# A change to a kernel

A Trainium2 kernel in raw Bass. Each change is traced through the code before it is run; then its result is given, and at the end why.

## The inputs

From the reference program:

~~~python
D_MODEL = 1024
BATCH = 1
SEQ = 1024
DEPTH = 1
D_MIX = D_MODEL
S5_WIDTH = D_MIX // 2
S5_GROUP = 16
S5_GROUPS = S5_WIDTH // S5_GROUP
S5_STATE = 64
ML_WIDTH = D_MIX - S5_WIDTH
ML_HEADS = 4
ML_HEAD_DIM = ML_WIDTH // ML_HEADS
ML_CHUNK = 64
CONV_WIDTH = 4
D_IN = S5_WIDTH + 4 * ML_WIDTH + 2 * ML_HEADS
N_EXPERTS = 32
TOP_K = 4
D_FF = D_MODEL
SWIGLU_LIMIT = 7.0
SWIGLU_ALPHA = 1.702
MOE_BLOCK = 128
RMS_EPS = 1e-5
LN_EPS = 1e-6
kernel_name = "hymba_s5_mlstm_moe_block"
~~~

The reference program's inputs, by name, type and shape:

~~~text
x: float32 [1, 1024, 1024]
norm_mix_g: float32 [1, 1024]
w_in: float32 [1, 1024, 2568]
s5_log_dt: float32 [1, 32]
s5_a_re: float32 [1, 32, 64]
s5_a_im: float32 [1, 32, 64]
s5_b_re: float32 [1, 32, 64, 16]
s5_b_im: float32 [1, 32, 64, 16]
s5_c_re: float32 [1, 32, 16, 64]
s5_c_im: float32 [1, 32, 16, 64]
s5_d: float32 [1, 512]
s5_w_glu: float32 [1, 512, 512]
s5_b_glu: float32 [1, 512]
ml_conv_w: float32 [1, 4, 1024]
ml_conv_b: float32 [1, 1024]
ml_b_gates: float32 [1, 8]
ml_norm_g: float32 [1, 512]
w_out: float32 [1, 1024, 1024]
norm_ffn_g: float32 [1, 1024]
w_router: float32 [1, 1024, 32]
b_router: float32 [1, 32]
w_up: float32 [1, 32, 1024, 2048]
b_up: float32 [1, 32, 2048]
w_down: float32 [1, 32, 1024, 1024]
b_down: float32 [1, 32, 1024]
norm_final_g: float32 [1024]
~~~

## The kernel

This version passes the check below. Parts that the changes do not touch are left out, as marked.

~~~python
from contextlib import ExitStack
import math
import concourse.bass as bass
from concourse import mybir
F32 = mybir.dt.float32
F32R = mybir.dt.float32r
BF16 = mybir.dt.bfloat16
U32 = mybir.dt.uint32
I32 = mybir.dt.int32
ALU = mybir.AluOpType
ACT = mybir.ActivationFunctionType
AX = mybir.AxisListType
# ... lines 13 to 17 left out
E = 32
# ... lines 19 to 29 left out
CHUNKS = 12
# ... lines 31 to 40 left out
GROUPS, GP, GN = 32, 16, 64
# ... lines 42 to 51 left out
QUAD = 4
QUADS = GROUPS // QUAD
# ... lines 54 to 56 left out
COS_AT = W3_COLS
SIN_AT = COS_AT + 512
V_AT = SIN_AT + 512
VB_AT = V_AT + 512
TAB_COLS = VB_AT + 512
# ... lines 62 to 68 left out
    def sem(name):
        sems.append(nc.alloc_semaphore(prefix + name))
        return sems[-1]
# ... lines 72 to 77 left out
def keep_tiles(nc, ctx):
    def sb(name, shape, dt):
        return ctx.enter_context(nc.sbuf_tensor("keep_" + name, shape, dt))
    return {
        "places": sb("places", [P, E * COLS + 1, 2], U32),
        "plan": sb("plan", [1, E], I32),
# ... lines 84 to 99 left out
def project(nc, p, u_dram, tabs, lags, rhos, gates_dram, mix):
    with ExitStack() as ctx:
        sb, ps, sem = allocators(nc, ctx, "pr_")
# ... lines 103 to 152 left out
        ring = [late_x[:, i * 512:(i + 1) * 512] for i in range(3)]
# ... lines 154 to 166 left out
        turned = sem("turned")
        t_hi = sem("t_hi")
        t_free = sem("t_free")
# ... lines 170 to 172 left out
        unit_ready = sem("unit_ready")
        unit_read = sem("unit_read")
        conv_step = sem("conv_step")
        silu_sig = sem("silu_sig")
        u_out = [sem(f"u_out{i}") for i in range(2)]
        pads_set = sem("pads_set")
        params_in, c_in, b_in, d_in = sem("params_in"), sem("c_in"), sem("b_in"), sem("d_in")
        dt_set, p_turned, rev_done, act_done, dve = (sem("dt_set"), sem("p_turned"), sem("rev_done"), sem("act_done"),
                                                     sem("dve"))
        e_done, w_ready, w3_done, k_ready, k7_set = sem("e_done"), sem("w_ready"), sem("w3_done"), sem("k_ready"), sem("k7_set")
        w3_out = [sem(f"w3_out{i}") for i in range(2)]
# ... lines 184 to 189 stand in the diff
        row_consts = sem("row_consts")
        ends_turned, ends_copied, carried_set = sem("ends_turned"), sem("ends_copied"), sem("carried_set")
        carried_spread, m_in_set = sem("carried_spread"), sem("m_in_set")
        rows_set, cols_ready, cols_set = sem("rows_set"), sem("cols_ready"), sem("cols_set")
        loc_set = sem("loc_set")
        late_raw = raw[:, 1, :, :].rearrange("p k n -> p (k n)")
        gate_rows = late_raw[0:HC, 0:2 * CH].rearrange("k (g t) -> k g t", g=2)
        b_rows = late_raw[0:HC, 2 * CH:5 * CH].rearrange("k (r t) -> k r t", r=3)
        zeros = late_raw[0:HC, 5 * CH:6 * CH]
        ones = late_raw[0:1, 6 * CH:7 * CH]
        chunk_ends = late_raw[0:1, 7 * CH:7 * CH + 2 * HC].rearrange("a (r k) -> a r k", r=2)
# ... lines 201 to 211 left out
        for n, (what, _, i) in enumerate(pieces):
# ... lines 213 to 216 left out
            elif what == "v":
# ... lines 218 to 221 left out
        FIRST = TILES * 2
# ... lines 223 to 230 left out
        TABLES_V = 2 * QUADS
        x_t = p["x"][0].rearrange("(j p) d -> p j d", p=P)
        w_in = p["w_in"][0].rearrange("(k p) n -> p k n", p=P)
        with nc.Block() as block:
# ... lines 235 to 244 left out
            def _(sp):
                for j in range(TT):
                    if j >= XB:
                        sp.wait_ge(turned, 2 * (j - XB + 1))
# ... lines 249 to 267 left out
                            sp.dma_start(gates_dram[g], gates[:, g, :]).then_inc(gates_out, 16)
                    sp.wait_ge(lo_done, n - PRAW + 1)
                    load_piece(sp, n)
                    if n == PRAW + 1:
                        with nc.allow_non_contiguous_dma(reason="64-byte runs"):
                            for which, tile in enumerate((in1, in2)):
                                names = ("s5_b_re", "s5_b_im") if which == 0 else ("s5_b_im", "s5_b_re")
                                for half in range(2):
                                    sp.dma_start(tile[GN * half:GN * (half + 1), :, :],
                                                 p[names[half]][0].rearrange("g n p -> n g p")).then_inc(b_in, 16)
                        sp.dma_start(K7, p["s5_d"][0:1, :].rearrange("a (g q) -> a g q", q=GP).to_broadcast([P, GROUPS, GP])).then_inc(d_in, 16)
                sp.wait_ge(gates_out, 32)
# ... lines 280 to 285 stand in the diff
                    pool.dma_start(conv_w[:, :, :], p["ml_conv_w"][0].rearrange("w (c p) -> p w c", p=P)).then_inc(small_in, 16)
                    pool.dma_start(conv_b[:, :], p["ml_conv_b"][0].rearrange("(c p) -> p c", p=P)).then_inc(small_in, 16)
                    pool.dma_start(b_gates[:, :], p["ml_b_gates"][0].rearrange("(g h) -> h g", h=HEADS)).then_inc(small_in, 16)
                pool.memset(neg_half[:, :], -0.5).then_inc(consts_set, 1)
                pool.memset(ident[:, :], 0.0).then_inc(consts_set, 1)
                pool.memset(at_end[:, :], 0.0).then_inc(consts_set, 1)
                for c in range(2 * HEADS):
                    pool.memset(mix["qk"][:, c, 0:CONV - 1], 0.0).then_inc(pads_set, 1)
                pool.wait_ge(consts_set, 3)
                pool.affine_select(out=ident[:, :], in_=ident[:, :], compare_op=ALU.not_equal, fill=1.0, base=0,
                                   pattern=[[-1, P]], channel_multiplier=1).then_inc(consts_set, 1)
# ... lines 297 to 312 left out
                for q in range(QUADS):
                    pool.wait_ge(w3_done, q + 1)
                    pool.dma_start(tabs[q][:, 0:W3_COLS], W3[q % 2].rearrange("p g n -> p (g n)")).then_inc(w3_out[q % 2], 16)
                pool.wait_ge(k7_set, 1)
                pool.dma_start(lags, K7.rearrange("p g q -> p (g q)")).then_inc(k7_out, 16)
                def store_table(n, q, at):
                    pool.wait_ge(table_set, n + 1)
                    pool.dma_start(tabs[q][:, at:at + 512], ring[n % 3]).then_inc(table_out[n % 3], 16)
                for q in range(QUADS):
                    store_table(2 * q, q, V_AT)
                    store_table(2 * q + 1, q, VB_AT)
                pool.wait_ge(lo_done, len(pieces) - 1)
                pool.memset(zeros, 0.0).then_inc(row_consts, 1)
                pool.memset(ones, 1.0).then_inc(row_consts, 1)
                pool.memset(carried, 0.0).then_inc(row_consts, 1)
# ... lines 328 to 343 stand in the diff
                def hi(n):
                    cols = GCOL if pieces[n][0] == "gates" else PC
                    act.wait_ge(raw_full[n % PRAW], 16 * (n // PRAW + 1))
                    if pieces[n][0] == "gates":
                        act.wait_ge(f_gates_in, 16)
                    if n >= 2:
                        act.wait_ge(piece_used, n - 1)
                    nc.scalar.copy(w_hi[:, n % 2, :, 0:cols], raw[:, n % PRAW, :, 0:cols]).then_inc(hi_done, 1)
                def square(j):
                    act.wait_ge(x_in[j % XB], 16 * (j // XB + 1))
                    if j:
                        act.wait_ge(squared, j)
                    nc.scalar.activation(work[:, :], x_tile(j), ACT.Square, accum_out=sumsq[:, j:j + 1]).then_inc(squared, 1)
                def turned_in(j):
                    for half in range(2):
                        act.wait_ge(turned, 2 * j + half + 1)
                        nc.scalar.copy(h_hi[:, 4 * half:4 * half + 4, j * P:(j + 1) * P],
                                       ps_t[half][:, :].rearrange("p (k t) -> p k t", k=4)).then_inc(t_hi, 1)
                def read(m):
# ... lines 363 to 368 left out
                    elif what == "gates":
# ... lines 370 to 375 left out
                    elif what == "u":
# ... lines 377 to 380 left out
                    elif what == "v":
                        if i == 0 and part == 0:
                            act.wait_ge(table_set, TABLES_V)
# ... lines 384 to 386 left out
                    else:
                        if i == 0 and part == 0:
                            act.wait_ge(w3_out[0], 16 * QUADS // 2)
                            act.wait_ge(w3_out[1], 16 * QUADS // 2)
# ... lines 391 to 413 left out
                for m in range(FIRST, len(units)):
# ... lines 415 to 430 left out
                    if 0 <= m - QUAD_AT - 1 < QUADS:
# ... lines 432 to 453 left out
            def _(pe):
                def turn(j):
                    pe.wait_ge(scaled, j + 1)
                    for half in range(2):
                        if j:
                            pe.wait_ge(t_free, 2 * j + half - 1)
# ... lines 460 to 462 left out
                        mm.then_inc(turned, 1)
# ... lines 464 to 488 left out
                for quarter in range(2):
                    for m in range(FIRST):
                        n, _, i, _ = units[m]
                        if m == 0:
                            pe.wait_ge(t_free, 2 * 2 * (quarter + 1))
# ... lines 494 to 505 left out
                        elif m < 2:
                            turn(2 + m)
                for m, (n, what, i, part) in enumerate(units):
                    if m < FIRST:
                        continue
                    if m == FIRST:
                        pe.wait_ge(t_free, 2 * TT)
# ... lines 513 to 534 left out
                    if m == last_unit[n]:
                        pe.wait_ge(unit_ready, m + 1)
                        pe.sem_inc(piece_used, 1)
                    if m == FIRST + 1:
                        turn_params()
                    if 0 <= m - QUAD_AT < QUADS:
# ... lines 541 to 557 left out
            def _(v):
# ... lines 559 to 574 left out
                for j in range(TT):
                    if j + 1 < TT and j != 1:
                        norm(j + 1)
                    for half in range(2):
                        v.wait_ge(t_hi, 2 * j + half + 1)
                        v.tensor_tensor(h_lo[:, 4 * half:4 * half + 4, j * P:(j + 1) * P],
                                        ps_t[half][:, :].rearrange("p (k t) -> p k t", k=4),
                                        h_hi[:, 4 * half:4 * half + 4, j * P:(j + 1) * P].bitcast(F32),
                                        ALU.subtract).then_inc(t_free, 1)
# ... lines 584 to 696 left out
                    if q >= 2:
                        v.wait_ge(k_ready, q - 1)
                    link(v.tensor_tensor(E_in[q % 2], over_steps(Bbar, q), over_channels(rev_re, q), ALU.mult))
                    link(v.tensor_tensor(E_tmp, over_steps(Bswap, q), over_channels(rev_im, q), ALU.mult))
                    v.tensor_tensor(E_in[q % 2], E_in[q % 2], E_tmp, ALU.add).then_inc(e_done, 1)
                def lags_read():
                    v.wait_ge(d_in, 16)
                    link(v.tensor_tensor(K7, K7, at_end[:, :].unsqueeze(1).to_broadcast([P, GROUPS, GP]), ALU.mult))
                    v.wait_ge(k_ready, QUADS)
                    v.tensor_tensor(K7, K7, ps_k[:, :].rearrange("p (g q) -> p g q", g=GROUPS), ALU.add).then_inc(k7_set, 1)
                def table(n, shape, a, b, c, d, op):
# ... lines 708 to 714 stand in the diff
                    v.tensor_tensor(to, to, tmp, op).then_inc(table_set, 1)
                def out_tables(q):
                    table(2 * q, shape, over_steps(Cc, q), over_channels(pow_re[:, :, 1:], q),
                          over_steps(Cs, q), over_channels(pow_im[:, :, 1:], q), ALU.subtract)
                    table(2 * q + 1, shape, over_steps(Cs, q), over_channels(signed_re, q),
                          over_steps(Cc, q), over_channels(signed_im, q), ALU.add)
                def fine_and_coarse_turns():
                    half_a = tab_tmp[:, 0:256].rearrange("p (g j) -> p g j", g=GROUPS)
                    half_b = tab_tmp[:, 256:512].rearrange("p (g j) -> p g j", g=GROUPS)
                    link(v.tensor_copy(cj[:, :, 0], cos8))
                    link(v.tensor_scalar(sj[:, :, 0], sin8, neg_sgn[:, 0:1], None, ALU.mult))
# ... lines 726 to 744 left out
                def turn_tables(q):
# ... lines 746 to 749 left out
                    table(TABLES_V + 2 * q, turn_shape, coarse(ci), fine(cj), coarse(si), fine(sj), ALU.subtract)
                    table(TABLES_V + 2 * q + 1, turn_shape, coarse(si), fine(cj), coarse(ci), fine(sj), ALU.add)
# ... lines 752 to 789 left out
                for q in range(2, QUADS - 1):
                    out_tables(q)
                lo(9)
                out_tables(QUADS - 1)
# ... lines 794 to 819 left out
                for q in range(QUADS):
# ... lines 821 to 826 left out
    sb, ps, sem = allocators(nc, ctx, "st_")
# ... lines 828 to 838 left out
def mlstm(nc, p, u_dram, tabs, lags, rhos, mix, st):
    with ExitStack() as ctx:
        sb, ps, sem = allocators(nc, ctx, "mlstm_")
# ... lines 842 to 894 left out
        with nc.Block() as block:
            @block.sync
            def _(sp):
# ... lines 898 to 903 left out
                for q in range(TAB_RING):
                    sp.dma_start(st["tab"][:, q, :], tabs[q]).then_inc(st["tab_in"][q], 16)
# ... lines 906 to 1120 left out
def s5(nc, p, g_dram, tabs, mix, st):
    with ExitStack() as ctx:
        sb, ps, sem = allocators(nc, ctx, "s5_")
# ... lines 1124 to 1160 left out
        with nc.Block() as block:
            @block.sync
            def _(sp):
                def load_tab(q):
                    sp.wait_ge(y_ready, q - RING + 1)
                    sp.dma_start(tab[:, q % RING, :], tabs[q]).then_inc(tab_in[q % RING], 16)
# ... lines 1167 to 1197 left out
            def _(pe):
# ... lines 1199 to 1222 left out
                for q in range(QUADS):
                    if q + 1 < QUADS:
# ... lines 1225 to 1231 left out
                pe.wait_ge(s_read, QUADS)
# ... lines 1233 to 1245 left out
            def _(act):
# ... lines 1247 to 1262 left out
                for q in range(QUADS):
                    if q + 1 < QUADS:
# ... lines 1265 to 1274 left out
            def _(v):
# ... lines 1276 to 1280 left out
                def states(q):
                    at = q % 2
                    cos, sin = part(q, COS_AT), part(q, SIN_AT)
# ... lines 1284 to 1312 left out
                for q in range(QUADS):
# ... lines 1314 to 1319 left out
                gelu(QUADS - 2)
                cubed(QUADS - 1)
                gelu(QUADS - 1)
# ... lines 1323 to 1330 left out
def project_out_route(nc, p, h3_dram, t_dram, table, mix, keep):
    with ExitStack() as ctx:
        sb, ps, sem = allocators(nc, ctx, "por_")
# ... lines 1334 to 1423 left out
        turned, tT_set, logits_ready = sem("turned"), sem("tT_set"), sem("logits_ready")
# ... lines 1425 to 1441 left out
        with nc.Block() as block:
# ... lines 1443 to 1525 left out
            def _(act):
# ... lines 1527 to 1529 left out
                def turned_in(j):
                    for half in range(2):
                        act.wait_ge(turned, 2 * j + half + 1)
# ... lines 1533 to 1572 left out
            def _(pe):
# ... lines 1574 to 1578 left out
                def turn(j):
# ... lines 1580 to 1583 left out
                    for half in range(2):
# ... lines 1585 to 1589 left out
                        mm.then_inc(turned, 1)
# ... lines 1591 to 1672 left out
            def _(v):
# ... lines 1674 to 1692 left out
                def norm(j):
                    v.wait_ge(rstd_set, j + 1)
                    v.wait_ge(gain_in, 16)
                    if j >= 2:
                        v.wait_ge(normed_out[j % 2], 16 * (j // 2))
                        v.wait_ge(turned, 2 * (j - 1))
# ... lines 1699 to 1747 left out
                def plan():
# ... lines 1749 to 1758 left out
                    link(v.scalar_tensor_tensor(keep["plan"][:, :], over[:, :], -3.0, plan_c[:, :], ALU.mult, ALU.add))
# ... lines 1760 to 1805 left out
                plan()
# ... lines 1807 to 1809 left out
def experts(nc, p, t_dram, h3_dram, keep, out):
    with ExitStack() as ctx:
        sb, ps, sem = allocators(nc, ctx, "ex_")
# ... lines 1813 to 1851 left out
        chunk_used = sem("chunk_used")
        t_full = sem("t_full")
        t_hi = sem("t_hi")
        t_free = sem("t_free")
# ... lines 1856 to 1901 left out
            return raw[:, j // 2 - 2, j % 2 * 2:j % 2 * 2 + 2, :].rearrange("p a n -> p (a n)")
        w_up, w_down = p["w_up"][0], p["w_down"][0]
        def piece(e, j):
            if j < 8:
                w, half, rows = w_up, (j // 2) % 2 * F + (j // 4) * 512, (j % 2) * 4
            else:
                w, half, rows = w_down, (j % 2) * 512, (j // 2 - 4) * 4
            src = w[bass.ds(e, 1), rows * P:(rows + 4) * P, half:half + 512]
            return src.rearrange("a (k p) n -> p (a k) n", p=P)
        MAIN = E
        FILLS, FIRST = 8, 2
# ... lines 1913 to 1919 stand in the diff
            return 2 * (blocks if kind is ALONE else blocks - 1) + half * blocks
        def next_turn_no(blocks):
            return 4 * blocks - 2
        def count_of(kind, blocks, i):
            return 1 if i < turns(kind, blocks) - 1 else FILLS - i
        def turned(n, kind, blocks, i):
            return n * FILLS + (FIRST + (i + 1 if i < turns(kind, blocks) - 1 else FILLS))
        def g_bank(half, b, blocks):
            return ps_g[half if blocks == 1 else b]
        def l_bank(half, b, blocks):
            return ps_l[half if blocks == 1 else b]
# ... lines 1931 to 1935 left out
            return half if blocks == 1 else b
        def passes(eng, e, body):
            plan = eng.value_load(keep["plan"][0:1, bass.ds(e, 1)], min_val=1, max_val=8 * 2 * E + 7)
            n = eng.snap(plan >> 3)
            with eng.If((plan & 1) > 0):
                body(n, e, 2, plan)
            with eng.If((plan & 4) > 0):
                body(n, e, 2, plan, AHEAD, True)
            with eng.If((plan & 2) > 0):
                body(n + (plan & 1), e, 1, plan)
        def passes_of_pe(eng, e, body):
# ... lines 1947 to 1955 stand in the diff
            e = LAST_E
            plan = eng.value_load(keep["plan"][0:1, e:e + 1], min_val=1, max_val=8 * 2 * E + 7)
            n = eng.snap(plan >> 3)
            with eng.If((plan & 1) > 0):
                with eng.If((plan & 2) > 0):
                    body(n, e, 2, plan, AHEAD)
                with eng.Else():
                    body(n, e, 2, plan, LAST)
            with eng.If((plan & 2) > 0):
                body(n + (plan & 1), e, 1, plan, LAST)
        def more_items(eng, body, end=None, most=None):
            if most is None:
                most = eng.value_load(keep["most"][0:1, 0:1], min_val=0, max_val=T)
            with eng.If(most > SLOTS):
                for w in range(1, WAVES):
                    with eng.Fori(0, E) as e:
                        at = (w - 1) * E
                        more = eng.value_load(keep["more"][0:1, bass.ds(e + at, 1)], min_val=0, max_val=1)
                        with eng.If(more > 0):
                            n = eng.value_load(keep["order"][0:1, bass.ds(e + at, 1)], min_val=E,
                                               max_val=2 * WAVES * E)
                            body(n, e, w, 2)
                            body(n + 1, e, w, 1)
                if end is not None:
                    end()
        with nc.Block() as block:
            @block.sync
            def _(sp):
                sp.dma_start(bias_rows[0:E, :], p["b_up"][0]).then_inc(bias_in, 16)
                sp.dma_start(bias_rows[E:2 * E, :], p["b_up"][0]).then_inc(bias_in, 16)
                def load(n, e, j):
                    sp.wait_ge(lo_done, n * CHUNKS + (j + 1))
# ... lines 1988 to 1993 left out
                def norm_all_but_last(n, blocks):
# ... lines 1995 to 1998 left out
                    for j in range(TT):
                        if j == 4:
                            sp.wait_ge(lo_done, n * CHUNKS + (LOW + RAW_USED))
# ... lines 2002 to 2006 left out
                    sp.sem_inc(rows_written, 1)
# ... lines 2008 to 2014 left out
                def one_pass(n, e, blocks, plan, kind=None, small=False):
                    for j in range(CHUNKS):
                        load(n, e, j)
                    if kind is LAST:
                        norm_all_but_last(n, blocks)
                with sp.Fori(0, E - 1) as e:
                    passes(sp, e, one_pass)
                last_passes(sp, one_pass)
                def later(n, e, w, blocks):
                    for j in range(CHUNKS):
# ... lines 2025 to 2027 left out
            def _(pool):
# ... lines 2029 to 2035 left out
                def pass_on(turn):
                    if turn is not None:
# ... lines 2038 to 2079 left out
                def last_pass(n, at, turn, blocks):
# ... lines 2081 to 2085 left out
                    pool.wait_ge(t_full, n * FILLS + (FIRST + 2 * (blocks - 1)))
# ... lines 2087 to 2115 left out
                def one_pass(n, e, blocks, plan, kind=AHEAD, small=False):
                    n = pool.snap(n)
                    own, after = e * COLS, e * COLS + COLS
                    if blocks == 2:
                        after = after - single_follows(e, plan) * (COLS - PAIR)
                    else:
                        own = own + (plan & 1) * PAIR
                    if kind is AHEAD:
                        pool.wait_ge(t_full, n * FILLS + (FIRST + 2 * (blocks - 1)))
                        for b in range(PAIR):
                            pool.wait_ge(x_full[b], n * 16 + 16)
                        pass_on(n * 4 + 2)
                        gather(n + 1, pool.snap(after), n * 4 + 3)
                    if kind is LAST:
                        last_pass(n, pool.snap(own), n * 4 + 2, blocks)
                    else:
                        scatter(n, pool.snap(own), n * 4 + 4, blocks)
# ... lines 2133 to 2140 left out
                with pool.Fori(0, E - 1) as e:
                    passes(pool, e, one_pass)
                most = pool.value_load(keep["most"][0:1, 0:1], min_val=0, max_val=T)
                plan = pool.value_load(keep["plan"][0:1, E - 1:E], min_val=1, max_val=8 * 2 * E + 7)
                last = pool.snap((plan >> 3) + ((plan >> 1) & (plan & 1)))
                last_passes(pool, one_pass)
                def later(n, e, w, blocks):
                    n = pool.snap(n)
                    pool.wait_ge(rows_written, 1)
                    at = e * COLS + (w * BLOCKS + (PAIR if blocks == 1 else 0))
                    pool.wait_ge(t_full, n * FILLS + FIRST)
# ... lines 2152 to 2159 left out
                def norm_again():
                    carry_on(2)
                    pool.wait_ge(carried, 2)
                    pool.sem_inc(all_added, 1)
# ... lines 2164 to 2169 left out
            def _(act):
                def hi(n, j, wait):
                    act.wait_ge(raw_full[j % RAW], n * (16 * CHUNKS // RAW) + 16 * (j // RAW + 1))
                    if wait:
                        act.wait_ge(chunk_used, n * CHUNKS + USED)
                    nc.scalar.copy(w_hi[:, j % SPLIT, :, :], raw[:, j % RAW, :, :]).then_inc(hi_done, 1)
                def hi_ahead(n, j):
                    act.wait_ge(raw_full[j % RAW], n * (16 * CHUNKS // RAW) + 16 * (j // RAW + 1))
                    act.wait_ge(chunk_used, n * CHUNKS + (USED + j - SPLIT + 1))
                    nc.scalar.copy(w_hi[:, j % SPLIT, :, :], raw[:, j % RAW, :, :]).then_inc(hi_done, 1)
                def x_high(n, kind, blocks, b, i, rows=P):
                    for half in range(2):
                        act.wait_ge(t_full, turned(n, kind, blocks, i + half))
                        nc.scalar.copy(x_hi[:, b, 4 * half:4 * half + 4, 0:rows],
                                       ps_t[half][:, :].rearrange("p (k t) -> p k t", k=4)[:, :, 0:rows]).then_inc(
                                           t_hi, count_of(kind, blocks, i + half))
                def h_high(n, kind, half, blocks, small):
                    for b in range(blocks):
                        rows = SMALL if small and b else P
                        i = h_turn_no(kind, half, blocks) + b
                        act.wait_ge(t_full, turned(n, kind, blocks, i))
                        nc.scalar.activation(h_hi[:, b, 4 * half:4 * half + 4, 0:rows],
                                             ps_t[i % 2][:, :].rearrange("p (k t) -> p k t", k=4)[:, :, 0:rows],
                                             ACT.Copy, scale=1.0 / ALPHA).then_inc(
                                           t_hi, count_of(kind, blocks, i))
                def silu(n, half, blocks, small):
                    act.wait_ge(chunk_used, n * CHUNKS + (USED + 4 * half + 2))
# ... lines 2197 to 2204 left out
                def under_out(n, j, bank):
                    act.wait_ge(chunk_used, n * CHUNKS + (USED + j + 1))
                    nc.scalar.copy(under[0:SMALL, j % 4 // 2 if j < 8 else j % 2, :], bank[SMALL:P, :]).then_inc(glu_done, 1)
                def y_out(n, j, read, blocks, small):
                    act.wait_ge(chunk_used, n * CHUNKS + (USED + j + 1))
# ... lines 2210 to 2231 left out
                def item(n, kind, blocks, small=False):
                    if kind is not ALONE:
                        for b in range(1, blocks):
                            x_high(n, kind, blocks, b, x_turn_no(kind, b), SMALL if small else P)
                        hi(n, SPLIT - 1, True)
                    for j in range(CHUNKS):
                        if small and j in (1, 5):
                            under_out(n, j, g_bank(j // 4, 1, blocks))
                        if small and j in (3, 7):
                            under_out(n, j, l_bank(j // 4, 1, blocks))
                        if small and j in (10, 11):
                            under_out(n, j, y_bank(j, 1, blocks))
                        if j in (1, 5):
                            silu(n, j // 4, blocks, small)
                        if j in (6, 8):
                            h_high(n, kind, j // 8, blocks, small)
                        if j == 10:
                            y_out(n, 10, y_a_read, blocks, small)
                        if j == 11:
                            y_out(n, 11, y_b_read, blocks, small)
                        if j + SPLIT < CHUNKS or (kind is AHEAD and j < CHUNKS - 1):
# ... lines 2253 to 2258 stand in the diff
                    if kind is LAST:
                        for b in range(blocks):
                            square_row(b)
                act.wait_ge(bias_in, 32)
                act.wait_ge(bias_plus, 1)
                nc.scalar.activation(warm[0:2 * E, :], bias_rows[0:2 * E, 0:1], ACT.Silu).then_inc(y_a_read, 1)
                nc.scalar.copy(warm2[0:2 * E, :], bias_rows[0:2 * E, 0:1]).then_inc(y_b_read, 1)
                hi(0, 0, False)
                for half in range(2):
                    act.wait_ge(t_full, half + 1)
                    nc.scalar.copy(x_hi[:, 0, 4 * half:4 * half + 4, :],
                                   ps_t[half][:, :].rearrange("p (k t) -> p k t", k=4)).then_inc(t_hi, 1)
# ... lines 2271 to 2273 left out
                def one_pass(n, e, blocks, plan, kind=AHEAD, small=False):
                    item(act.snap(n), kind, blocks, small)
                with act.Fori(0, E - 1) as e:
                    passes(act, e, one_pass)
                last_passes(act, one_pass)
                def later(n, e, w, blocks):
                    n = act.snap(n)
# ... lines 2281 to 2284 left out
                    item(n, ALONE, blocks)
# ... lines 2286 to 2290 left out
            def _(v):
                def lo(n, j):
                    v.wait_ge(hi_done, n * CHUNKS + (j + 1))
# ... lines 2294 to 2300 left out
                def x_low(n, kind, blocks, b, i, e=None, small=False):
                    for half in range(2):
                        if b and half:
                            choose_second(e, small)
                        v.wait_ge(t_hi, turned(n, kind, blocks, i + half))
                        rows = slice(4 * half, 4 * half + 4)
                        if small:
                            v.tensor_tensor(x_hi[:, b, rows, SMALL:P],
                                            ps_t[half][:, :].rearrange("p (k t) -> p k t", k=4)[:, :, 0:SMALL],
                                            x_hi[:, b, rows, 0:SMALL].bitcast(F32), ALU.subtract).then_inc(
                                                t_free, count_of(kind, blocks, i + half))
                            continue
                        v.tensor_tensor(x_lo[:, b, rows, :], ps_t[half][:, :].rearrange("p (k t) -> p k t", k=4),
                                        x_hi[:, b, rows, :].bitcast(F32), ALU.subtract).then_inc(
                                            t_free, count_of(kind, blocks, i + half))
                def h_low(n, kind, half, blocks, small):
                    for b in range(blocks):
                        i = h_turn_no(kind, half, blocks) + b
                        v.wait_ge(t_hi, turned(n, kind, blocks, i))
                        rows = slice(4 * half, 4 * half + 4)
                        if small and b:
                            v.scalar_tensor_tensor(h_hi[:, b, rows, SMALL:P],
                                            ps_t[i % 2][:, :].rearrange("p (k t) -> p k t", k=4)[:, :, 0:SMALL], 1.0 / ALPHA,
                                            h_hi[:, b, rows, 0:SMALL].bitcast(F32), ALU.mult, ALU.subtract).then_inc(
                                                t_free, count_of(kind, blocks, i))
                            continue
                        v.scalar_tensor_tensor(h_lo[:, b, rows, :], ps_t[i % 2][:, :].rearrange("p (k t) -> p k t", k=4), 1.0 / ALPHA,
                                        h_hi[:, b, rows, :].bitcast(F32), ALU.mult, ALU.subtract).then_inc(
                                            t_free, count_of(kind, blocks, i))
# ... lines 2330 to 2336 left out
                def hide(n, half, blocks, small):
                    if small:
                        fold(n, l_bank(half, 1, blocks), 1, 4 * half + 4).then_inc(lin_read, 1)
                    else:
                        v.wait_ge(chunk_used, n * CHUNKS + (USED + 4 * half + 4))
# ... lines 2342 to 2373 left out
                def item(n, kind, blocks, e, e_next, small=False):
                    if kind is not ALONE:
                        for b in range(1, blocks):
                            x_low(n, kind, blocks, b, x_turn_no(kind, b), e, small)
                        lo(n, SPLIT - 1)
                    for j in range(CHUNKS):
                        if small and j in (1, 5):
                            gate_fold(n, j // 4, blocks)
                        if j in (3, 7):
                            hide(n, j // 4, blocks, small)
                        if j in (6, 8):
                            h_low(n, kind, j // 8, blocks, small)
                        if small and j >= 10:
                            y_fold(n, j, blocks)
                        if j == 9 and kind is AHEAD:
                            choose(n + 1, e_next)
                        if j + SPLIT < CHUNKS or (kind is AHEAD and j < CHUNKS - 1):
# ... lines 2391 to 2396 stand in the diff
                v.memset(x_rows[:, :, :], 0.0).then_inc(x_init, 1)
                v.memset(bias_hl[2 * E:P, :].bitcast(F32), 0.0).then_inc(bias_set, 1)
                v.wait_ge(bias_in, 32)
                v.tensor_scalar(bias_rows[0:2 * E, F:2 * F], bias_rows[0:2 * E, F:2 * F], 1.0, None, ALU.add).then_inc(bias_plus, 1)
                v.wait_ge(bias_plus, 1)
                choose(0, 0)
                lo(0, 0)
                for half in range(2):
                    v.wait_ge(t_hi, half + 1)
                    rows = slice(4 * half, 4 * half + 4)
                    v.tensor_tensor(x_lo[:, 0, rows, :], ps_t[half][:, :].rearrange("p (k t) -> p k t", k=4),
                                    x_hi[:, 0, rows, :].bitcast(F32), ALU.subtract).then_inc(t_free, 1)
# ... lines 2409 to 2413 left out
                def one_pass(n, e, blocks, plan, kind=AHEAD, small=False):
                    e_next = e + 1 - single_follows(e, plan) if blocks == 2 else e + 1
                    item(v.snap(n), kind, blocks, e, e_next, small)
                with v.Fori(0, E - 1) as e:
                    passes(v, e, one_pass)
                last_passes(v, one_pass)
                def later(n, e, w, blocks):
                    n = v.snap(n)
# ... lines 2422 to 2426 left out
                    item(n, ALONE, blocks, e, None)
# ... lines 2428 to 2432 left out
            def _(pe):
                def bank(n, kind, blocks, i):
                    if i < 2:
                        pe.wait_ge(t_free, n * FILLS + FIRST)
                    else:
                        pe.wait_ge(t_free, turned(n, kind, blocks, i - 2))
                    return ps_t[i % 2]
                def x_turn(n, kind, blocks, b, i):
                    pe.wait_ge(x_full[b], n * 16 + (16 if i < next_turn_no(blocks) else 32))
                    for half in range(2):
                        to = bank(n, kind, blocks, i + half)
                        for k in range(4):
                            mm = pe.transpose(to[:, k * P:(k + 1) * P],
                                              x_rows[:, b, (4 * half + k) * P:(4 * half + k + 1) * P], ident[:, :])
                        mm.then_inc(t_full, count_of(kind, blocks, i + half))
                def h_turn(n, kind, half, blocks):
                    pe.wait_ge(hidden_done, n * 4 + (half + 1))
                    for b in range(blocks):
# ... lines 2451 to 2455 left out
                        mm.then_inc(t_full, count_of(kind, blocks, i))
# ... lines 2457 to 2459 left out
                def multiply(n, kind, j, blocks, full, mine):
                    pe.wait_ge(lo_done, n * CHUNKS + (LOW + j + 1))
                    s = j % SPLIT
                    up = j < 8
                    part = j % 2 if up else j // 2 - 4
                    first_part = mine[0] == 0
                    if j in (2, 8):
                        pe.wait_ge((y_b_read, y_a_read)[j // 8], n + 1)
                    elif j == 4 and blocks > 1:
                        pe.wait_ge(glu_done, n * 10 + 3)
                    elif j in (6, 9) and blocks > 1:
                        pe.wait_ge(lin_read, n * 4 + 2 * (j // 3 - 1))
                    if j == 0 and first_part:
# ... lines 2473 to 2479 stand in the diff
                            else:
                                pe.wait_ge(t_free, n * FILLS + (FIRST + 2 * b + 2))
                        if j in (8, 10):
                            pe.wait_ge(t_free, turned(n, kind, blocks, h_turn_no(kind, j // 2 - 4, blocks) + b))
                        if up:
                            half = j // 4
                            to = (g_bank, l_bank)[(j // 2) % 2](half, b, blocks)
                            hi_in, lo_in = x_hi, x_lo
                        else:
                            to = y_bank(j, b, blocks)
                            hi_in, lo_in = h_hi, h_lo
                        for k in range(4):
# ... lines 2492 to 2494 left out
                            if b and k == 3:
                                if full is None:
                                    low_rows(to, lo_in, b, part, s)
                                else:
                                    with pe.If(full > 0):
                                        low_rows(to, lo_in, b, part, s)
                            pe.matmul(to[:, :], hi_in[:, b, kk, :], w_hi[:, s, k, :], start=first, stop=False)
                            mm = pe.matmul(to[:, :], hi_in[:, b, kk, :], w_lo[:, s, k, :], start=False,
                                           stop=last and b > 0)
                            if b == 0:
                                mm = pe.matmul(to[:, :], lo_in[:, b, kk, :], w_hi[:, s, k, :], start=False, stop=last)
                        if up and part == 1:
                            if j == 1:
                                pe.wait_ge(bias_set, 2)
                            col = (j // 2) % 2 * F + (j // 4) * 512
# ... lines 2510 to 2516 stand in the diff
                                multiply(n, kind, j, blocks, full, (b,))
                    for j in range(2 * (blocks - 1), CHUNKS):
                        multiply(n, kind, j, blocks, full, range(blocks))
                        if j == 5:
                            h_turn(n, kind, 0, blocks)
# ... lines 2522 to 2528 stand in the diff
                    for k in range(4):
                        mm = pe.transpose(ps_t[half][:, k * P:(k + 1) * P],
                                          x_rows[:, 0, (4 * half + k) * P:(4 * half + k + 1) * P], ident[:, :])
# ... lines 2532 to 2542 stand in the diff
                        x_turn(n, ALONE, blocks, b, x_turn_no(ALONE, b))
                    item(n, ALONE, blocks)
                more_items(pe, later)
def hybrid_block(nc, p, out):
    def dram(name, shape):
        return nc.dram_tensor(name, shape, F32, kind="Internal").ap()
    u = dram("u", [S5W, T])
    g = dram("g", [S5W, T])
    tabs = dram("tabs", [QUADS, P, TAB_COLS])
    lags = dram("lags", [P, GROUPS * GP])
    rhos = dram("rhos", [P, GROUPS])
# ... lines 2554 to 2557 left out
    with ExitStack() as outer:
        keep = keep_tiles(nc, outer)
        with ExitStack() as ctx:
            mix = mixer_tiles(nc, ctx)
            project(nc, p, u, tabs, lags, rhos, gates, mix)
            with ExitStack() as ctx2:
                st = state_tiles(nc, ctx2)
                mlstm(nc, p, u, tabs, lags, rhos, mix, st)
                s5(nc, p, g, tabs, mix, st)
# ... lines 2567 to 2586 left out
~~~

## The check

Each version is built for the chip and then run in the instruction-level simulator with its race detector on. The run must end, and the outputs must be finite and agree with the reference within bounds. A version can fail by a data race, a semaphore race, a deadlock, NaN or inf, wrong values, a read of memory that it has not written, or a refusal by the build. The simulator fills memory that was never written with NaN and refuses most reads of bytes that still belong to an earlier tile. The race detector takes semaphore waits and drains, with what follows from them, as order. Queue order serves between TensorE's matmuls and transposes, except in the row-tile case below; on another engine it does not order a compute instruction's write after an earlier compute instruction's read, whatever the distance. It also counts as data races, when nothing orders them, two engines on one PSUM bank and 32-partition quadrant, reads included; two matmuls from different row tiles of one tiling mode into one bank and quadrant; and two Pool instructions in which different Q7 cores both read or both write the same 16 partitions, the cores being counted from each operand's start partition. A wait on an engine's compute instruction covers its earlier compute instructions. Most reads of SBUF or PSUM bytes last written under another tensor's name are refused, padding included.

## Change 1, to the kernel above

~~~diff
--- before.py
+++ after.py
@@ -184,6 +184,7 @@
         k7_out, rho_set, rho_out = sem("k7_out"), sem("rho_set"), sem("rho_out")
         table_set = sem("table_set")
         table_out = [sem(f"table_out{i}") for i in range(3)]
+        turns_out = [sem(f"turns_out{i}") for i in range(3)]
         ones_set = sem("ones_set")
         abs_set, exp_set, log_set = sem("abs_set"), sem("exp_set"), sem("log_set")
         gates_out, gates_in = sem("gates_out"), sem("gates_in")
@@ -280,6 +281,12 @@
                 sp.wait_ge(lo_done, len(pieces) - 1)
                 for g in range(2):
                     sp.dma_start(gate_rows[:, g, :], gates_dram[g].rearrange("h (c t) -> (h c) t", c=NC)).then_inc(gates_in, 16)
+                for n in range(TABLES_V, 2 * TABLES_V):
+                    q, at = (n - TABLES_V) // 2, (COS_AT, SIN_AT)[n % 2]
+                    sp.wait_ge(table_set, n + 1)
+                    sp.dma_start(tabs[q][:, at:at + 512], ring[n % 3]).then_inc(turns_out[n % 3], 16)
+                for i in range(3):
+                    sp.wait_ge(turns_out[i], 16 * len([n for n in range(TABLES_V, 2 * TABLES_V) if n % 3 == i]))
             @block.gpsimd
             def _(pool):
                 with nc.allow_non_contiguous_dma(reason="small parameters, channels to partitions"):
@@ -328,16 +335,13 @@
                 pool.wait_ge(rho_set, 1)
                 pool.dma_start(rhos, s["rho1"][:, :]).then_inc(rho_out, 16)
                 pool.memset(mix["v"][:, :, :, HD:HD + 1], 1.0).then_inc(ones_set, 1)
-                for q in range(QUADS):
-                    store_table(TABLES_V + 2 * q, q, COS_AT)
-                    store_table(TABLES_V + 2 * q + 1, q, SIN_AT)
                 for i in range(2):
                     pool.wait_ge(u_out[i], 16 * (S5W // P) // 2)
                     pool.wait_ge(w3_out[i], 16 * QUADS // 2)
                 pool.wait_ge(k7_out, 16)
                 pool.wait_ge(rho_out, 16)
                 for i in range(3):
-                    pool.wait_ge(table_out[i], 16 * len(range(i, 4 * QUADS, 3)))
+                    pool.wait_ge(table_out[i], 16 * len(range(i, TABLES_V, 3)))
                 pool.wait_ge(ones_set, 1)
             @block.scalar
             def _(act):
@@ -708,7 +712,9 @@
                     inner = dict(zip("ab", shape[2:]))
                     to = ring[n % 3].rearrange("p (g a b) -> p g a b", g=QUAD, **inner)
                     tmp = tab_tmp.rearrange("p (g a b) -> p g a b", g=QUAD, **inner)
-                    if n >= 3:
+                    if n >= TABLES_V + 3:
+                        v.wait_ge(turns_out[n % 3], 16 * len([i for i in range(TABLES_V, n) if i % 3 == n % 3]))
+                    elif n >= 3:
                         v.wait_ge(table_out[n % 3], 16 * (n // 3))
                     link(v.tensor_tensor(to, a, b, ALU.mult))
                     link(v.tensor_tensor(tmp, c, d, ALU.mult))
@@ -1913,7 +1919,9 @@
         USED, LOW, LAST_E = 1, RAW, E - 1
         AHEAD, LAST, ALONE = "the next pass's first block too", "no next pass", "all blocks its own"
         def turns(kind, blocks):
-            return 4 * blocks - (2 if kind is LAST else 0)
+            return 4 * blocks
+        def turns_left_out(blocks):
+            return FILLS - next_turn_no(blocks)
         def x_turn_no(kind, b):
             return 2 * (b if kind is ALONE else b - 1)
         def h_turn_no(kind, half, blocks):
@@ -1947,9 +1955,9 @@
             plan = eng.value_load(keep["plan"][0:1, bass.ds(e, 1)], min_val=1, max_val=8 * 2 * E + 7)
             n = eng.snap(plan >> 3)
             with eng.If((plan & 5) > 0):
-                body(n, e, 2, plan, AHEAD, eng.snap(plan & 1))
+                body(n, e, 2, plan, eng.snap(e * 2 - (plan & 2)) < 2 * LAST_E, eng.snap(plan & 1))
             with eng.If((plan & 2) > 0):
-                body(n + (plan & 1), e, 1, plan)
+                body(n + (plan & 1), e, 1, plan, e < LAST_E)
         def single_follows(e, plan):
             return 1 if e is LAST_E else (plan & 2) >> 1
         def last_passes(eng, body):
@@ -2253,6 +2261,8 @@
                             hi_ahead(n, j + SPLIT)
                         if j == 9 and kind is AHEAD:
                             x_high(n, kind, blocks, 0, next_turn_no(blocks))
+                        if j == 9 and kind is LAST:
+                            act.sem_inc(t_hi, turns_left_out(blocks))
                         if kind is LAST and j in (6, 7, 8):
                             for t in range(4 if j == 8 else 2):
                                 square(2 * j - 12 + t, 0)
@@ -2391,6 +2401,8 @@
                             lo(n, j + SPLIT)
                         if j == 9 and kind is AHEAD:
                             x_low(n, kind, blocks, 0, next_turn_no(blocks))
+                        if j == 9 and kind is LAST:
+                            v.sem_inc(t_free, turns_left_out(blocks))
                     if kind is LAST:
                         norm_all_but_last(n, blocks)
                 v.memset(unused[:, :], 0.0).then_inc(lo_done, LOW)
@@ -2473,7 +2485,7 @@
                         pe.wait_ge(pick_set, n + 1)
                     for b in mine:
                         if j == 0:
-                            if kind is AHEAD or kind is LAST:
+                            if kind is AHEAD:
                                 if b + 1 < blocks:
                                     x_turn(n, kind, blocks, b + 1, x_turn_no(kind, b + 1))
                                 pe.wait_ge(t_free, n * FILLS + (FIRST + 2 * b))
@@ -2510,7 +2522,7 @@
                             mm = pe.matmul(to[:, :], pick[:, b, :], bias_hl[:, col:col + 512], start=False, stop=True)
                     if mine[-1] == blocks - 1:
                         mm.then_inc(chunk_used, 1)
-                def item(n, kind, blocks, full=None):
+                def item(n, kind, blocks, full=None, ahead=None):
                     if blocks == 2:
                         for b in range(2):
                             for j in range(2):
@@ -2522,7 +2534,10 @@
                         if j == 8:
                             h_turn(n, kind, 1, blocks)
                         if j == 9 and kind is AHEAD:
-                            x_turn(n, kind, blocks, 0, next_turn_no(blocks))
+                            with pe.If(ahead):
+                                x_turn(n, kind, blocks, 0, next_turn_no(blocks))
+                            with pe.Else():
+                                pe.sem_inc(t_full, turns_left_out(blocks))
                 pe.wait_ge(ident_set, 3)
                 pe.wait_ge(x_full[0], 16)
                 for half in range(2):
@@ -2532,11 +2547,10 @@
                         if half == 0 and k == 0:
                             mm.then_inc(chunk_used, USED)
                     mm.then_inc(t_full, 1)
-                def one_pass(n, e, blocks, plan, kind=AHEAD, full=None):
-                    item(pe.snap(n), kind, blocks, full)
-                with pe.Fori(0, E - 1) as e:
+                def one_pass(n, e, blocks, plan, ahead, full=None):
+                    item(pe.snap(n), AHEAD, blocks, full, ahead)
+                with pe.Fori(0, E) as e:
                     passes_of_pe(pe, e, one_pass)
-                last_passes(pe, one_pass)
                 def later(n, e, w, blocks):
                     n = pe.snap(n)
                     for b in range(blocks):
~~~

### Trace

1. The hunks, in order.
- 184: three new semaphores `turns_out[0..2]`.
- 281: SP stores tables n = 16..31 from `ring[n % 3]` into `tabs[q]` at `COS_AT`/`SIN_AT`, waits on `table_set`, increments `turns_out`, then makes closing waits.
- 335: Pool loses those 16 stores; its closing `table_out` waits shrink to `range(i, TABLES_V, 3)`.
- 712: in `table`, VectorE waits on `turns_out` for n ≥ 19 and on `table_out` for 3 ≤ n < 19.
- 1919: `turns` no longer shortens LAST; new `turns_left_out`.
- 1955: `passes_of_pe` passes a runtime `ahead` flag in place of a kind.
- 2261: ScalarE `sem_inc(t_hi, …)` at j = 9 of LAST.
- 2401: VectorE `sem_inc(t_free, …)` at j = 9 of LAST.
- 2485, 2522, 2534, 2547: PE runs every main pass as AHEAD over `Fori(0, E)`; when `ahead` is false, `pe.sem_inc(t_full, …)` replaces the last `x_turn`; `last_passes(pe, …)` is removed.

2. Ring reuse. QUADS = 8, TABLES_V = 16. Can VectorE overwrite a slot before its store completes? Tables 16, 17, 18 (slots 1, 2, 0) wait `table_out` ≥ 16·5, 16·5, 16·6. Pool's stores per slot are: slot 0 six (0..15), slot 1 five (1..13), slot 2 five (2..14), so 96, 80, 80 are reached and cover stores 13, 14, 15. Table 19 (slot 1) counts [16] and waits for 16. Table 21 (slot 0) counts [18] and waits for 16. Table 31 (slot 1) counts [16, 19, 22, 25, 28] and waits for 80, which covers store 28. A slot holds one DMA at a time, since store n needs `table_set` n+1, which follows that wait. The suspicion closes on `v.wait_ge(turns_out[n % 3], …)`.

3. Closing waits. SP expects slot 0: 18..30, five, 80; slot 1: 16..31, six, 96; slot 2: 17..29, five, 80. Pool expects 96, 80, 80. All equal the stores issued. The source is SBUF and the destination is DRAM; `tabs` is F32 and the dtype of `late_x` is left out. The Trainium skill's "DMA: Bandwidth & Descriptors" allows casts only from GpSimd, and no printed line shows a cast here. The new SP loop sits after SP's other work, so the gate loads are already issued. The VectorE work between the tables is left out.

4. The `ahead` flag. For two blocks, 2e − (plan & 2) < 62. For e ≤ 30 it holds. For e = 31 with `plan & 2` set, 60 < 62 holds, matching `body(n, e, 2, plan, AHEAD)` in `last_passes`. Without that bit it is false, matching LAST. For one block, `e < LAST_E` is false only at 31, which is LAST. The flags agree. In `last_passes` only bits 1 and 2 are served, while PE now also tests `plan & 4` at e = 31. The plan's construction is left out, so that case is not judged.

5. Hunk 2485. PE no longer receives LAST, so dropping `or kind is LAST` removes no wait; every main pass takes the AHEAD branch.

6. Counts in LAST, with FILLS = 8, FIRST = 2 and base B = 8n + 2.
- One block: `turns` = 4, `next_turn_no` = 2, left out 6. The h turns are i = 0, 1, each count 1 (i < 3), giving B+2, and the `sem_inc` brings B+8. Before the change, i = 1 carried 7, for the same total.
- Two blocks: `turns` = 8, left out 2. Turns 0..5 count 1 each, giving B+6, then B+8.

Totals match on all three semaphores, so later waits at `n * FILLS + FIRST` are reachable and no count hangs.

7. Order of `pe.sem_inc(t_full, …)` against waits, one block. PE issues `h_turn(…, 1, …)` after j = 8; its last transpose carries `then_inc(t_full, 1)`, taking B+1 to B+2. Then `multiply` j = 9 runs, then the `sem_inc` of 6. ScalarE's `h_high` at j = 8 waits `t_full` ≥ `turned` = B+2. Can that wait be met by the `sem_inc` rather than by the transposes? The Trainium skill's "PSUM — Partial Sum Buffer" warns that a sequencer increment waits only for earlier instructions to be dispatched, not completed. The printed waits in `multiply` j = 9 are:
- `lo_done` ≥ n·12 + LOW + 10, a weight split that VectorE issues SPLIT chunks ahead, before its `h_low` at j = 8;
- `lin_read` only when blocks > 1, and it comes from `hide`, which precedes the h turn;
- `pick_set` only at j = 0;
- the `t_free` wait on the h turn only for `j in (8, 10)`: j = 8 covers half 0, and half 1 is waited at j = 10, after the `sem_inc`.

No printed line makes PE wait for the half-1 transposes, or for anything after them, before the increment. The passing code guards its similar increment with `pe.wait_ge(unit_ready, m + 1)` directly before `pe.sem_inc(piece_used, 1)`; the new one has no such line. From B+1 the `sem_inc` gives B+7 ≥ B+2, so ScalarE's wait has two possible satisfiers, and one leaves `ps_t[1]` still being written.

8. The same with two blocks. Half-1 turns are i = 4, 5. `bank` for i = 5 waits `t_free` for turn 3 only. ScalarE waits B+5 and B+6. An early +2 from B+4 meets both. The gap is the same whichever pass is last.

9. `act.sem_inc(t_hi, …)` at j = 9. The `h_high` activations at j = 8 increment `t_hi` on completion, and VectorE's `h_low` waits for B+2 (one block). Between them ScalarE runs `square`. `hi_ahead(n, 9)` exists only if 9 + SPLIT < 12, and its `chunk_used` wait for chunk 9 does not depend on `h_high` half 1, because j = 9 uses part 0 and waits no `t_free`. The body of this `square` is left out. No printed line orders the increment after the activation.

10. `v.sem_inc(t_free, …)` at j = 9 follows `h_low` half 1 with no `lo` call between in LAST. PE's j = 10 wait for B+2 could be met by the +6 while `h_lo` is still being written. Nothing printed between them waits for VectorE's `h_low`, so this increment is also loose on the printed lines.

11. Legality. `sem_inc` is already used on PE, `If` and `Else` are already used on these engines, and the new operands are semaphores and register comparisons. Whether `pe.If` accepts a comparison made outside it, the Trainium skill does not say. No space is added.

12. Weighing. The table move is sound: slot reuse and closing counts agree. The experts' totals agree too, so a deadlock is not expected. A last pass happens on every run, and in it three bare sequencer increments land on semaphores whose pending waits were meant for engine completions, with no wait between. The first met is PE's `sem_inc(t_full, …)` against ScalarE's `h_high` wait. The PSUM and `h_lo` races only follow from those ambiguous waits, so they rank second. A build refusal of the new condition is a lesser possibility. The forecast is a semaphore race.

Verdict before the run: it fails with a semaphore race (chance of passing: 20 in 100).

### Result

The version failed with a semaphore race.

~~~text
SemaphoreRace: Activation (I-8692) waits for semaphore $109 ex_t_full >= 268, which can be met by PE (I-11372) (incremented it to 268) and also by PE (I-11408) (incremented it to 274): on hardware the wait may pass after either.
~~~

## Trying a fix

Step 7 found this: with n = 33, B = 266, Activation's wait for `ex_t_full` 268 is B+2, PE I-11372 the transposes' increment and I-11408 the bare addition of 6. PE needs its completed turns awaited before `sem_inc`, and so does VectorE, where step 10 names the same slip; step 9 suspects it on ScalarE.

~~~diff
--- before.py
+++ after.py
@@ -2263,4 +2263,5 @@
                             x_high(n, kind, blocks, 0, next_turn_no(blocks))
                         if j == 9 and kind is LAST:
+                            act.wait_ge(t_hi, turned(n, kind, blocks, next_turn_no(blocks) - 1))
                             act.sem_inc(t_hi, turns_left_out(blocks))
                         if kind is LAST and j in (6, 7, 8):
@@ -2403,4 +2404,5 @@
                             x_low(n, kind, blocks, 0, next_turn_no(blocks))
                         if j == 9 and kind is LAST:
+                            v.wait_ge(t_free, turned(n, kind, blocks, next_turn_no(blocks) - 1))
                             v.sem_inc(t_free, turns_left_out(blocks))
                     if kind is LAST:
@@ -2538,4 +2540,5 @@
                                 x_turn(n, kind, blocks, 0, next_turn_no(blocks))
                             with pe.Else():
+                                pe.wait_ge(t_full, turned(n, kind, blocks, next_turn_no(blocks) - 1))
                                 pe.sem_inc(t_full, turns_left_out(blocks))
                 pe.wait_ge(ident_set, 3)
~~~

Each added wait is for B+2 with one block or B+6 with two, exactly what the h turns give, so every bare increment follows the increments that pending waits counted. The engine waits only for its own issued work, so no cycle arises, and totals stay at B+8. The remaining risk is a second fault in left-out lines or in the runtime `ahead` path at the last expert; it weighs little. Chance of passing: 85 in 100.

The patched version passed the check.

The pass confirms the three waits together; none was tested alone, and the patched version was not run on a chip. The patch cures the fault and keeps the whole change. The forecast's "exactly what the h turns give" is false for two blocks: B+6 also counts two x turns. No further place shows in the printed lines.

## Why change 1 failed

The deciding rule is in the Trainium skill's "PSUM — Partial Sum Buffer": a sequencer-only instruction waits for earlier engine instructions to be dispatched, not completed. So the filler could release `h_high` while `ps_t[1]` may still be written. On a chip that can be a bank collision or stale `h_hi` (not run). In the earlier kernel LAST's filler rode on the transpose itself through `count_of`.

The trace in hindsight. The verdict was right, by the right cause, and step 7 decided it. Step 9 misnames a call: at j = 9 the code has `hi_ahead(n, j + SPLIT)`, which is chunk 9 + SPLIT, not `hi_ahead(n, 9)`, and in LAST it does not run there. The `chunk_used` wait for chunk 9 that the step describes belongs to the former, so it does not stand between either. Step 12's "no wait between" is too strong: step 7 itself lists waits that stand between, but none of them orders PE's increment.

The result settles step 11's doubt: the build accepted the `pe.If(ahead)` condition. The message names neither of the faults that steps 9 and 10 suspect; the patch puts a wait of the same kind before each of those increments, and no run shows that either would have been reported. The patched version keeps the table move of steps 2 and 3 unchanged. Step 3 (dtype of `late_x`), step 4 (`plan & 4` at e = 31) and step 9 (body of `square`) rested on left-out lines.

To carry over. When a count moves from `then_inc` on an engine instruction to a bare `sem_inc`, list every wait on that semaphore that the new amount could meet early. Check that the issuing engine first waits on something that follows those waits, on the completed increments that they count, or on a later compute instruction of its own, or that it drains first.
